# A change to a kernel

A Trainium2 kernel in Tile. Each change is traced through the code before it is run; then its result is given, and at the end why.

## The inputs

From the reference program:

~~~python
D_MODEL = 1024
BATCH = 1
SEQ = 512
DEPTH = 2
N_MIXERS = 2
N_A = (DEPTH + 1) // 2
N_B = DEPTH // 2
HG_HEAD_DIM = 128
HG_HEADS = D_MODEL // HG_HEAD_DIM
HG_DIM = HG_HEADS * HG_HEAD_DIM
HG_CHUNK = 64
D_INNER = 2 * D_MODEL
SSM_HEAD_DIM = 64
SSM_HEADS = D_INNER // SSM_HEAD_DIM
SSM_GROUPS = 8
SSM_HPG = SSM_HEADS // SSM_GROUPS
SSM_STATE = 128
SSM_CONV = 5
SSD_CHUNK = 128
GN = SSM_GROUPS * SSM_STATE
CONV_DIM = D_INNER + 2 * GN
B_PROJ = 2 * D_INNER + 2 * GN + 2 * SSM_HEADS
D_FF = ((8 * D_MODEL // 3 + 255) // 256) * 256
FFN_CONV = 3
EPS = 1e-6
kernel_name = "hgrn2_mamba2_convglu_bidir_hybrid"
_first_inputs = setup_inputs
_narrow_inputs = setup_inputs
~~~

The reference program's inputs, by name, type and shape:

~~~text
x: float32 [1, 512, 1024]
norm1_w: float32 [2, 1024]
norm2_w: float32 [2, 1024]
a_w_in: float32 [1, 1024, 5120]
a_lb_logits: float32 [3, 1024]
a_norm_w: float32 [1, 128]
a_w_out: float32 [1, 1024, 1024]
b_w_in: float32 [1, 1024, 6208]
b_conv_w: float32 [1, 5, 4096]
b_conv_b: float32 [1, 4096]
b_dt_bias: float32 [1, 2, 32]
b_a_log: float32 [1, 2, 32]
b_d_skip: float32 [1, 32]
b_norm_w: float32 [1, 2048]
b_w_out: float32 [1, 2048, 1024]
ffn_w_in: float32 [2, 1024, 5632]
ffn_conv_w: float32 [2, 3, 2816]
ffn_conv_b: float32 [2, 2816]
ffn_w_out: float32 [2, 2816, 1024]
final_norm_w: float32 [1024]
~~~

## The kernel

This version passes the check below. Parts that the changes do not touch are left out, as marked.

~~~python
# ... lines 1 to 3 stand in the diff
from concourse import mybir
from concourse._compat import with_exitstack
from concourse.masks import make_identity
F32 = mybir.dt.float32
F32R = mybir.dt.float32r
I32 = mybir.dt.int32
U8 = mybir.dt.uint8
AF = mybir.ActivationFunctionType
ALU = mybir.AluOpType
PSUM = bass.MemoryType.PSUM
DRAM = bass.MemoryType.DRAM
P = 128
T = 512
NB = T // P
D = 1024
ND = D // P
EPS = 1e-6
HGH = 8
DI = 2048
NG = 8
# ... lines 24 to 29 stand in the diff
    return bass.AP(tensor=ap.tensor, offset=ap.offset + offset, ap=[ap.ap[0], *dims])
@with_exitstack
def tile_trunk(ctx: ExitStack, tc: tile.TileContext, x, norm1_w, norm2_w, a_w_in, a_lb_logits, a_norm_w, a_w_out,
               b_w_in, b_conv_w, b_conv_b, b_dt_bias, b_a_log, b_d_skip, b_norm_w, b_w_out,
               ffn_w_in, ffn_conv_w, ffn_conv_b, ffn_w_out, final_norm_w, out):
    nc = tc.nc
    V, A, G, PE = nc.vector, nc.scalar, nc.gpsimd, nc.tensor
    cst = ctx.enter_context(tc.tile_pool(name="cst", bufs=1))
    wp = ctx.enter_context(tc.tile_pool(name="wp", bufs=2))
    ps = ctx.enter_context(tc.tile_pool(name="ps", bufs=3, space=PSUM))
    dram = ctx.enter_context(tc.tile_pool(name="dram", bufs=1, space=DRAM))
    def proj_ps():
        return ps.tile([P, T], F32, tag="pp", name="pp", bufs=3)
    def misc_ps():
        return ps.tile([P, T], F32, tag="pm", name="pm", bufs=5)
    ident = cst.tile([P, P], F32, name="ident")
    make_identity(nc, ident)
# ... lines 47 to 50 left out
    h = [cst.tile([P, T], F32, name=f"h{d}") for d in range(ND)]
    uhi = [cst.tile([P, T], F32R, name=f"uhi{d}") for d in range(ND)]
    ulo = [cst.tile([P, T], F32R, name=f"ulo{d}") for d in range(ND)]
    rbc = cst.tile([P, T], F32, name="rbc")
    ssum = cst.tile([P, T], F32, name="ssum")
    rtok = cst.tile([P, NB], F32, name="rtok")
    xp_ctx = ExitStack()
    xpool = xp_ctx.enter_context(tc.tile_pool(name="inp", bufs=1, reuse_waits="tile"))
    xt = xpool.tile([P, 4, NB, 256], F32, name="xt")
    for c in range(4):
        nc.sync.dma_start(xt[:, c], x[0, :, c * 256:(c + 1) * 256].rearrange("(b p) f -> p b f", p=P))
    masks = {}
    colp = cst.tile([P, 4, P], F32, name="colp")
    with tc.tile_pool(name="init", bufs=1, reuse_waits="tile") as ip:
        rows = ip.tile([P, 4, P], F32, name="rows")
        def rowload(g, r, src):
            n = src.shape[0]
            nc.scalar.dma_start(rows[r:r + n, g, :], src)
            return (g, r)
        W_N1 = rowload(0, 0, norm1_w.rearrange("l (d p) -> (l d) p", p=P))
        W_N2 = rowload(0, 16, norm2_w.rearrange("l (d p) -> (l d) p", p=P))
        W_FN = rowload(0, 32, final_norm_w.rearrange("(d p) -> d p", p=P))
# ... lines 73 to 82 left out
        for g, n in enumerate((113, 128, 98, 110)):
            pt = misc_ps()
            PE.transpose(pt[:, :n], rows[:n, g, :], ident[:n, :n])
            V.tensor_copy(colp[:, g, :n], pt[:, :n])
        def col(w, i):
            return colp[:, w[0], w[1] + i:w[1] + i + 1]
# ... lines 89 to 98 left out
        for i, l in enumerate((l0, l1, l2)):
            V.tensor_tensor(lex[:, i, :], l, lmx, ALU.subtract)
        A.activation(fl(lex), fl(lex), AF.Exp)
        V.tensor_tensor(lsm, lex[:, 0, :], lex[:, 1, :], ALU.add)
        V.tensor_tensor(lsm, lsm, lex[:, 2, :], ALU.add)
        V.reciprocal(lsm, lsm)
        V.tensor_tensor(lb, lex[:, 0, :], lsm, ALU.mult)
        V.tensor_scalar(olb, lb, -1.0, 1.0, ALU.mult, ALU.add)
# ... lines 107 to 109 left out
        G.iota(ti, pattern=[[1, P]], base=0, channel_multiplier=0)
        xf = ip.tile([P, P], F32, name="xf")
        ge = ip.tile([P, P], F32, name="ge")
        mU = cst.tile([P, P], U8, name="mU")
        V.tensor_tensor(mU, si, ti, ALU.is_le)
        V.tensor_tensor(si, si, ti, ALU.bitwise_xor)
        V.tensor_copy(xf, si)
        masks[0] = cst.tile([P, P], U8, name="m0")
        V.tensor_scalar(masks[0], xf, 0.0, None, ALU.is_equal)
        for m in (2, 4, 8, 16, 32):
            masks[m] = cst.tile([P, P], U8, name=f"m{m}")
            V.tensor_scalar(ge, xf, float(m), None, ALU.is_ge)
            V.scalar_tensor_tensor(masks[m], xf, float(2 * m), ge, ALU.is_lt, ALU.mult)
    def pv(p):
# ... lines 124 to 158 stand in the diff
    def weave(fill, jobs):
        todo = sorted(((t, i) for i, (_, times) in enumerate(jobs) for t in times), reverse=True)
        t = 0.0
        for c in fill:
            t += c
            while todo and todo[-1][0] <= t:
                next(jobs[todo.pop()[1]][0], None)
        while todo:
            next(jobs[todo.pop()[1]][0], None)
    def even(a, b, n):
        return [a + (b - a) * i / n for i in range(n)]
    def run(g):
# ... lines 171 to 179 stand in the diff
        else:
            sq = tmp.tile([P, T], F32, tag="pr", name="sq", bufs=2)
            A.activation(sq, h[d], AF.Square)
            V.tensor_tensor(ssum, ssum, sq, ALU.add)
    def stats(tmp, bc=True):
# ... lines 185 to 192 stand in the diff
            for b in range(NB):
                V.tensor_scalar(dg[:, b * P:(b + 1) * P], ident, rtok[:, b:b + 1], None, ALU.mult)
# ... lines 195 to 230 stand in the diff
        ylo = [pool.tile([P, T], F32R, name=f"ylo{i}") for i in range(HGH)]
        def t2k(tag, bufs, name=None):
            return pool.tile([P, T], F32, tag=tag, name=name or tag, bufs=bufs)
# ... lines 234 to 244 stand in the diff
                A.activation(s, t, AF.Sigmoid)
# ... lines 246 to 276 stand in the diff
                t = t2k("pr", 2)
                V.tensor_tensor(t, p, rbc, ALU.mult)
                s = t2k("sg_", 1)
                A.activation(s, t, AF.Sigmoid)
                g.append(t2k("g", 3))
                V.tensor_tensor(g[i], t, s, ALU.mult)
        def mix(hd):
            q, F, v, g = heads[hd]
            i = hd % 2
            KF, QB, QF, KB = range(4)
            kq = pool.tile([P, 4, T], F32, tag="kq", name="kq", bufs=2)
            A.activation(kq[:, KF, :], F[:, 0, :], AF.Copy, scale=-1.0, bias=1.0)
            A.activation(kq[:, KB, :], F[:, 1, :], AF.Copy, scale=-1.0, bias=1.0)
            V.tensor_tensor(kq[:, QF, :], q, F[:, 0, :], ALU.mult)
            V.tensor_tensor(kq[:, QB, :], q, F[:, 1, :], ALU.mult)
            at0, at1 = t2k("at0", 2), t2k("at1", 1)
            at2 = pool.tile([P, NB, 256], F32, tag="at2", name="at2", bufs=1)
            diag = pv(at0)
# ... lines 295 to 298 left out
            ks = t2k("km", 2)
            V.tensor_tensor(ks, kq[:, KF, :], kq[:, KB, :], ALU.add)
            p0 = misc_ps()
            for b in range(NB):
                bs = slice(b * P, b * P + P)
                PE.matmul(p0[:, bs], ks[:, bs], q[:, bs], start=True, stop=True)
            yield
            tot = F
            m = 1
            while m < P:
                n2 = T // (2 * m)
                if m < 64:
                    km = t2k("km", 2)
                    A.copy(km.rearrange("p (a b c) -> p a b c", b=2, c=m),
                           view(kq, 0, [[2 * m, n2], [3 * T + m, 2], [1, m]]))
                    pl = misc_ps()
                    for b in range(NB):
                        bs = slice(b * P, b * P + P)
                        qm = view(kq, T + b * P, [[2 * m, P // (2 * m)], [T + m, 2], [1, m]])
                        PE.matmul(pl[:, bs], km[:, bs], qm, start=True, stop=True)
                    if m == 1:
                        A.copy(diag, pv(pl))
                        V.copy_predicated(diag, bmask(masks[0]), pv(p0))
                    else:
                        V.copy_predicated(diag, bmask(masks[m]), pv(pl))
                else:
                    pl = misc_ps()
                    for b in range(NB):
                        PE.matmul(pl[0:64, b * P + 64:b * P + 128], kq[:, KF, b * P:b * P + 64],
                                  kq[:, QF, b * P + 64:b * P + 128], start=True, stop=True)
                        PE.matmul(pl[64:128, b * P:b * P + 64], kq[:, KB, b * P + 64:b * P + 128],
                                  kq[:, QB, b * P:b * P + 64], start=True, stop=True)
                    A.copy(pv(at0[0:64])[:, :, 64:128], pv(pl[0:64])[:, :, 64:128])
                    A.copy(pv(at0[64:128])[:, :, 0:64], pv(pl[64:128])[:, :, 0:64])
                w = T // m
                def tv(half):
                    return view(tot, half, [[w, 2], [2, n2], [0, m]])
                qk2 = view(kq, QF * T + m, [[T, 2], [2 * m, n2], [1, m]])
                kq1 = view(kq, 0, [[T, 2], [2 * m, n2], [1, m]])
# ... lines 338 to 340 left out
                V.tensor_tensor(nt, view(tot, 0, [[w, 2], [2, n2]]), view(tot, 1, [[w, 2], [2, n2]]), ALU.mult)
                tot = nt
                m *= 2
                yield
            pl = misc_ps()
            for s in range(NB):
                t = s ^ 1
                a, c = (KF, QF) if s < t else (KB, QB)
                PE.matmul(pl[:, s * P:(s + 1) * P], kq[:, a, s * P:(s + 1) * P], kq[:, c, t * P:(t + 1) * P],
                          start=True, stop=True)
            A.copy(at1, pl)
            yield
            for off, tb in ((QF * T + 3 * P, 2), (0, 1)):
                e = view(kq, off, [[T, 2], [1, P]])
                V.tensor_tensor(e, e, view(tot, tb, [[NB, 2], [0, P]]), ALU.mult)
            for half in range(2):
                pl = misc_ps()
                a, c = ((KF, QF), (KB, QB))[half]
                o = 256 * (1 - half)
                for b in range(2):
                    s = 2 * half + b
                    PE.matmul(pl[:, b * 256:(b + 1) * 256], kq[:, a, s * P:(s + 1) * P], kq[:, c, o:o + 256],
                              start=True, stop=True)
                A.copy(fl(at2[:, 2 * half:2 * half + 2, :]), pl)
                yield
            po = misc_ps()
            for t in range(NB):
                for s in range(NB):
                    PE.matmul(po[:, t * P:(t + 1) * P], at(s, t), v[:, s, i * P:(i + 1) * P],
                              start=s == 0, stop=s == NB - 1)
            on = t2k("on", 1)
            ss = pool.tile([P, NB], F32, tag="ss", name="ss", bufs=2)
            for t in range(NB):
                A.activation(on[:, t * P:(t + 1) * P], po[:, t * P:(t + 1) * P], AF.Square, accum_out=ss[:, t:t + 1])
            V.tensor_scalar(ss, ss, 1.0 / P, EPS, ALU.mult, ALU.add)
            rs = pool.tile([P, NB], F32, tag="rs", name="rs", bufs=2)
            G.tensor_tensor(rs, ss, nhalf, ALU.pow)
            for t in range(NB):
                A.activation(on[:, t * P:(t + 1) * P], po[:, t * P:(t + 1) * P], AF.Copy, scale=rs[:, t:t + 1])
            yield
            pt = misc_ps()
            for t in range(NB):
                PE.transpose(pt[:, t * P:(t + 1) * P], on[:, t * P:(t + 1) * P], ident)
            y = t2k("y", 1)
            V.scalar_tensor_tensor(y, pt, col(W_AN, 0), g[i], ALU.mult, ALU.mult)
            A.copy(yhi[hd], y)
            V.tensor_tensor(ylo[hd], y, yhi[hd].bitcast(F32), ALU.subtract)
            yield
# ... lines 389 to 447 stand in the diff
            return pool.tile([P, T], F32, tag=tag, name=tag, bufs=bufs)
        col_t = pool.tile([P, NB, NR], F32, name="col_t")
        ec_t = pool.tile([P, NB, NR], F32, name="ec_t")
        dec_t = pool.tile([P, NB, NR], F32, name="dec_t")
        dt_t = pool.tile([P, NB, NR], F32, name="dt_t")
        al_b = pool.tile([P, NR, NB], F32, name="al_b")
        dsk = pool.tile([P, NH], F32, name="dsk")
# ... lines 455 to 514 stand in the diff
            V.memset(t[:, T + 2:T + 4], 0.0)
        def conv(p, i, ch, tag, bufs):
            t = xp[i % 2]
            V.tensor_tensor(t[:, 2:T + 2], p, rbc, ALU.mult)
            c = t2k(tag, bufs)
            A.activation(c, t[:, 0:T], AF.Identity, scale=convcol(0, ch), bias=col(W_CB, ch))
            for k in range(1, 5):
# ... lines 522 to 543 stand in the diff
                z.append(t2k("sz", 2))
                for b in range(2):
                    bs = slice(b * 256, (b + 1) * 256)
                    A.activation(z[c][:, bs], p[:, bs], AF.Silu, scale=rtok[:, 2 * c + b:2 * c + b + 1])
        def h4(ap):
            return ap.rearrange("p n (h e) -> p n h e", e=64)
        def mix(g):
            sb, sc, sx0, sx1, z = groups[g]
            hs = 4 * g
            b_t = pool.tile([P, NB, P], F32, tag="bt", name="bt", bufs=1)
            pt = misc_ps()
            for b in range(NB):
                PE.transpose(pt[:, b * P:(b + 1) * P], sb[:, b * P:(b + 1) * P], ident)
            A.copy(fl(b_t), pt)
            pcb = misc_ps()
            for b in range(NB):
                bs = slice(b * P, (b + 1) * P)
                PE.matmul(pcb[:, bs], sb[:, bs], sc[:, bs], start=True, stop=True)
            cb = t2k("cb", 1)
            A.copy(cb, pcb)
            yield
            x_t = pool.tile([P, NB, 256], F32, tag="xt", name="xt", bufs=1)
            for c in range(2):
                pt = misc_ps()
                for b in range(2):
                    for i, sx in enumerate((sx0, sx1)):
                        o = b * 256 + i * P
                        tb = 2 * c + b
                        PE.transpose(pt[:, o:o + P], sx[:, tb * P:(tb + 1) * P], ident)
                A.copy(fl(x_t[:, 2 * c:2 * c + 2, :]), pt)
            yield
            def hv(t, c0, n, dr):
                return t[:, c0:c0 + n, dr * NH + hs:dr * NH + hs + 4].unsqueeze(3).to_broadcast([P, n, 4, 64])
            xds = []
            for dr in range(2):
                xd = pool.tile([P, 3, 256], F32, tag="xd", name="xd", bufs=2)
                V.tensor_tensor(h4(xd), h4(x_t[:, dr:dr + 3, :]), hv(dec_t, dr, 3, dr), ALU.mult)
                xds.append(xd)
            hin = []
            for dr in range(2):
                yield
# ... lines 585 to 593 stand in the diff
                        prev = order[n - 1]
                        r0 = dr * NH + hs
                        e = al_b[:, r0:r0 + 4, dr + c].unsqueeze(2).to_broadcast([P, 4, 64])
                        V.tensor_tensor(hi[:, c, :].rearrange("p (h e) -> p h e", e=64),
                                        hi[:, prev, :].rearrange("p (h e) -> p h e", e=64), e, ALU.mult)
                        V.tensor_tensor(hi[:, c, :], hi[:, c, :], dst, ALU.add)
                hin.append(hi)
            cd = pool.tile([P, NB], F32, tag="cd", name="cd", bufs=2)
            th = t2k("th", 1)
            for b in range(NB):
                bs = slice(b * P, (b + 1) * P)
                V.scalar_tensor_tensor(th[:, bs], cb[:, bs], 1.0, ident, ALU.mult, ALU.mult, accum_out=cd[:, b:b + 1])
            dx = pool.tile([P, NB, 4], F32, tag="dx", name="dx", bufs=2)
            V.tensor_tensor(dx, dt_t[:, :, NH + hs:NH + hs + 4], cd.unsqueeze(2).to_broadcast([P, NB, 4]), ALU.mult)
            V.tensor_tensor(dx, dx, dsk[:, hs:hs + 4].unsqueeze(1).to_broadcast([P, NB, 4]), ALU.add)
            y = pool.tile([P, NB, 256], F32, tag="y", name="y", bufs=1)
            V.tensor_tensor(h4(y), h4(x_t), dx.unsqueeze(3).to_broadcast([P, NB, 4, 64]), ALU.mult)
            py = [misc_ps(), misc_ps()]
            for j in range(4):
                hd = hs + j
                e2 = []
                for dr in range(2):
                    r = t2k("R", 4)
                    nc.sync.dma_start(r, ac_d[dr * NH + hd:dr * NH + hd + 1, :].to_broadcast([P, T]))
                    e = t2k(f"E{dr}", 2)
                    for b in range(NB):
                        bs = slice(b * P, (b + 1) * P)
                        A.activation(e[:, bs], r[:, bs], AF.Identity, bias=col_t[:, b, dr * NH + hd:dr * NH + hd + 1])
                    e2.append(e)
                V.copy_predicated(pv(e2[1]), bmask(mU), pv(e2[0]))
                w = e2[0]
                A.activation(e2[1], e2[1], AF.Exp)
                V.tensor_tensor(w, e2[1], cb, ALU.mult)
                yield
                for b in range(NB):
                    o = (b % 2) * 256 + j * 64
                    PE.matmul(py[b // 2][:, o:o + 64], w[:, b * P:(b + 1) * P], x_t[:, b, j * 64:(j + 1) * 64],
                              start=True, stop=True)
                dr, c0 = j // 2, 2 * (j % 2)
                cs = [c for c in range(c0, c0 + 2) if (c > 0 if dr == 0 else c < NB - 1)]
                po = misc_ps()
                for i, c in enumerate(cs):
                    PE.matmul(po[:, i * 256:(i + 1) * 256], sc[:, c * P:(c + 1) * P],
                              hin[dr][:, c - 1 if dr == 0 else c, :], start=True, stop=True)
                k = len(cs)
                t = t2k("pr", 2)
                tv = t.rearrange("p (n f) -> p n f", f=256)[:, 0:k, :]
                V.tensor_tensor(h4(tv), h4(po.rearrange("p (n f) -> p n f", f=256)[:, 0:k, :]),
                                hv(ec_t, cs[0], k, dr), ALU.mult)
                V.tensor_tensor(y[:, cs[0]:cs[0] + k, :], y[:, cs[0]:cs[0] + k, :], tv, ALU.add)
            ss = pool.tile([P, NB], F32, tag="ss", name="ss", bufs=2)
            for c in range(2):
                yv = fl(y[:, 2 * c:2 * c + 2, :])
                V.tensor_tensor(yv, yv, py[c], ALU.add)
                V.tensor_tensor(yv, yv, z[c], ALU.mult)
                for b in range(2):
                    bs = slice(b * 256, (b + 1) * 256)
                    A.activation(z[c][:, bs], yv[:, bs], AF.Square, accum_out=ss[:, 2 * c + b:2 * c + b + 1])
            V.tensor_scalar(ss, ss, 1.0 / 256, EPS, ALU.mult, ALU.add)
            rs = pool.tile([P, NB], F32, tag="rs", name="rs", bufs=2)
            G.tensor_tensor(rs, ss, nhalf, ALU.pow)
            for b in range(NB):
                A.activation(y[:, b, :], y[:, b, :], AF.Copy, scale=rs[:, b:b + 1])
            yield
            yield
            yield
            yield
            yhi, ylo = [], []
            for i in range(2):
                yhi.append(pool.tile([P, T], F32R, tag="yh", name="yh", bufs=6))
                ylo.append(pool.tile([P, T], F32R, tag="yl", name="yl", bufs=6))
                pt = misc_ps()
                for b in range(NB):
                    PE.transpose(pt[:, b * P:(b + 1) * P], y[:, b, i * P:(i + 1) * P], ident)
                n = col(W_BN, 2 * g + i)
                A.activation(yhi[i], pt, AF.Copy, scale=n)
                V.scalar_tensor_tensor(ylo[i], pt, n, yhi[i].bitcast(F32), ALU.mult, ALU.subtract)
            ys[g] = (yhi, ylo)
# ... lines 672 to 678 stand in the diff
                yield from proj_group(g)
                if 2 <= g < 6:
                    if g % 2 == 0:
                        part = out_part(g - 2, g, None)
                    for c in part:
                        yield c
                        left[g] -= c
                        if left[g] <= 0:
                            break
# ... lines 688 to 718 stand in the diff
_OUTS = [((1, 512, 1024), 'float32')]
def kernel(**inputs):
    import numpy as _np
    import concourse.bacc as _bacc
    import concourse.tile as _tile
    from concourse import mybir as _mybir
    from concourse.bass_utils import run_bass_kernel_spmd as _run
    nc = _bacc.Bacc("TRN2", target_bir_lowering=False, num_devices=1)
    arrays, args = {}, []
    for name in _INS:
        a = _np.ascontiguousarray(inputs[name])
        arrays[f"in_{name}_dram"] = a
        args.append(nc.dram_tensor(f"in_{name}_dram", a.shape, _mybir.dt.from_np(a.dtype), kind="ExternalInput").ap())
    for i, (shape, dtype) in enumerate(_OUTS):
        dt = _mybir.dt.from_np(_np.dtype(dtype))
        args.append(nc.dram_tensor(f"out_{i}_dram", shape, dt, kind="ExternalOutput").ap())
# ... lines 735 to 737 left out
    got = tuple(r.results[0][f"out_{i}_dram"] for i in range(len(_OUTS)))
    return got[0]
~~~

## The check

Each version is built for the chip and then run in the instruction-level simulator with its race detector on. The run must end, and the outputs must be finite and agree with the reference within bounds. A version can fail by a data race, a semaphore race, a deadlock, NaN or inf, wrong values, a read of memory that it has not written, or a refusal by the build. The simulator fills memory that was never written with NaN and refuses most reads of bytes that still belong to an earlier tile. Tile gives a tile its slot at its first write; tiles of one tag take their slots in the order in which the code first writes them, while other ready work may be reordered; a deadlock over slots is found when the kernel is built.

## Change 1, to the kernel above

~~~diff
--- before.py
+++ after.py
@@ -1,3 +1,4 @@
+from collections import deque
 from contextlib import ExitStack
 import concourse.bass as bass
 import concourse.tile as tile
@@ -24,6 +25,8 @@
 NH = 32
 DFF = 2816
 NFF = DFF // P
+FHALF = (12, 10)
+ARTANH = (0.11619523831039165, 0.1085165786592581, 0.14296291676788242, 0.19999850679099573, 0.33333333668798704)
 def fl(t):
     return t.rearrange("p a b -> p (a b)")
 def view(ap, offset, dims):
@@ -124,35 +127,58 @@
         return p.rearrange("p (a b) -> p a b", b=P)
     def bmask(m):
         return m.unsqueeze(1).to_broadcast([P, NB, P])
-    def slab(parts, nk):
-        whi = wp.tile([P, 8, 256], F32R, tag="whi", name="whi")
-        wlo = wp.tile([P, 8, 256], F32R, tag="wlo", name="wlo")
+    plan, ready = deque(), deque()
+    def want(key, parts, nk):
         for k0 in range(0, nk, 4):
-            k1 = min(nk, k0 + 4)
-            raw = wp.tile([P, 4, 256], F32, tag="raw", name="raw", bufs=3)
-            c0 = 0
-            for src in parts:
-                n = src.shape[1]
-                nc.sync.dma_start(raw[:, :k1 - k0, c0:c0 + n], src[k0 * P:k1 * P].rearrange("(k p) c -> p k c", p=P))
-                c0 += n
-            r = raw[:, :k1 - k0, :c0]
-            A.copy(whi[:, k0:k1, :c0], r)
-            V.tensor_tensor(wlo[:, k0:k1, :c0], r, whi[:, k0:k1, :c0].bitcast(F32), ALU.subtract)
-        return whi, wlo
+            plan.append((key, [x[k0 * P:min(nk, k0 + 4) * P] for x in parts]))
+    def want_out(key, w_out, k0, nk):
+        for c in range(4):
+            want((key, c), [w_out[k0 * P:(k0 + nk) * P, c * 256:(c + 1) * 256]], nk)
+    def piece(parts):
+        nk = parts[0].shape[0] // P
+        raw = wp.tile([P, 4, 256], F32, tag="raw", name="raw", bufs=3)
+        c0 = 0
+        for src in parts:
+            n = src.shape[1]
+            nc.sync.dma_start(raw[:, :nk, c0:c0 + n], src.rearrange("(k p) c -> p k c", p=P))
+            c0 += n
+        hi = wp.tile([P, 4, 256], F32R, tag="whi", name="whi", bufs=4)
+        lo = wp.tile([P, 4, 256], F32R, tag="wlo", name="wlo", bufs=4)
+        r = raw[:, :nk, :c0]
+        A.copy(hi[:, :nk, :c0], r)
+        V.tensor_tensor(lo[:, :nk, :c0], r, hi[:, :nk, :c0].bitcast(F32), ALU.subtract)
+        return hi, lo
+    def take(key, ahead=2):
+        got = []
+        while (ready or plan) and (ready[0][0] if ready else plan[0][0]) == key:
+            if not ready:
+                k, parts = plan.popleft()
+                ready.append((k, piece(parts)))
+            got.append(ready.popleft()[1])
+        assert got, key
+        while plan and len(ready) < ahead:
+            k, parts = plan.popleft()
+            ready.append((k, piece(parts)))
+        def part(i, k, c0, n=P):
+            return got[k // 4][i][:, k % 4, c0:c0 + n]
+        return part
     def mm3(dst, lhi, llo, rhi, rlo, start, stop):
         PE.matmul(dst, lhi, rhi, start=start, stop=False)
         PE.matmul(dst, lhi, rlo, start=False, stop=False)
         PE.matmul(dst, llo, rhi, start=False, stop=stop)
     def proj_ch(p, w, c0):
+        yield from proj_chs([(p, w, c0)])
+    def proj_chs(ps):
         for k in range(ND):
-            mm3(p, w[0][:, k, c0:c0 + P], w[1][:, k, c0:c0 + P], uhi[k], ulo[k], k == 0, k == ND - 1)
+            for p, w, c0 in ps:
+                mm3(p, w(0, k, c0), w(1, k, c0), uhi[k], ulo[k], k == 0, k == ND - 1)
             if k % 2:
-                yield 2
+                yield 2 * len(ps)
     def proj_tok(p, w, blks):
         for i, b in enumerate(blks):
             bs = slice(b * P, b * P + P)
             for k in range(ND):
-                mm3(p[:, i * 256:(i + 1) * 256], uhi[k][:, bs], ulo[k][:, bs], w[0][:, k, :], w[1][:, k, :],
+                mm3(p[:, i * 256:(i + 1) * 256], uhi[k][:, bs], ulo[k][:, bs], w(0, k, 0, 256), w(1, k, 0, 256),
                     k == 0, k == ND - 1)
                 if k % 4 == 3:
                     yield 2
@@ -171,9 +197,11 @@
         for _ in g:
             pass
     def prep(d, w, tmp):
+        split(d, w)
+        squares(d, tmp)
+    def split(d, w):
         A.activation(uhi[d], h[d], AF.Copy, scale=col(w, d))
         V.scalar_tensor_tensor(ulo[d], h[d], col(w, d), uhi[d].bitcast(F32), ALU.mult, ALU.subtract)
-        squares(d, tmp)
     def squares(d, tmp):
         if d == 0:
             A.activation(ssum, h[d], AF.Square)
@@ -185,8 +213,10 @@
         pst = misc_ps()
         for b in range(NB):
             PE.matmul(pst[:, b:b + 1], ssum[:, b * P:(b + 1) * P], ones[:, 0:1], start=True, stop=True)
+        scales(tmp, pst[:, 0:NB], bc)
+    def scales(tmp, sums, bc=True):
         ms = tmp.tile([P, NB], F32, tag="ms", name="ms", bufs=2)
-        V.tensor_scalar(ms, pst[:, 0:NB], 1.0 / D, EPS, ALU.mult, ALU.add)
+        V.tensor_scalar(ms, sums, 1.0 / D, EPS, ALU.mult, ALU.add)
         G.tensor_tensor(rtok, ms, nhalf, ALU.pow)
         if bc:
             dg = tmp.tile([P, T], F32, tag="pr", name="dg", bufs=2)
@@ -195,36 +225,66 @@
             pb = misc_ps()
             PE.matmul(pb, ones, dg, start=True, stop=True)
             A.copy(rbc, pb)
-    def out_proj(w_out, k0, yhi, ylo, after):
+    def out_proj(key, yhi, ylo, after):
         nk = len(yhi)
         for c in range(4):
-            ws = []
-            for s in range(0, nk, 8):
-                n = min(8, nk - s)
-                r = (k0 + s) * P
-                ws.append((slab([w_out[r:r + n * P, c * 256:(c + 1) * 256]], n), s, n))
+            w = take((key, c))
             for i in range(2):
                 d = 2 * c + i
                 p = proj_ps()
-                for (whi, wlo), s, n in ws:
-                    for k in range(n):
-                        mm3(p, whi[:, k, i * P:(i + 1) * P], wlo[:, k, i * P:(i + 1) * P], yhi[s + k], ylo[s + k],
-                            s + k == 0, s + k == nk - 1)
-                        if k % 2:
-                            yield 2
+                for k in range(nk):
+                    mm3(p, w(0, k, i * P), w(1, k, i * P), yhi[k], ylo[k], k == 0, k == nk - 1)
+                    if k % 2:
+                        yield 2
                 V.tensor_tensor(h[d], h[d], p, ALU.add)
                 if after is not None:
                     after(d)
+    w_in = a_w_in[0]
+    for j in range(HGH // 2):
+        for i in range(5):
+            want(("a", j, i), [w_in[:, 1024 * i + 256 * j:1024 * i + 256 * (j + 1)]], ND)
+    want_out("ao0", a_w_out[0], 0, 6)
+    want_out("ao1", a_w_out[0], 6, 2)
+    def want_ffn(l):
+        w_in, f = ffn_w_in[l], 0
+        for n in FHALF:
+            for f0 in range(f, f + n, 2):
+                want((l, "g", f0), [w_in[:, f0 * P:f0 * P + 256]], ND)
+                want((l, "v", f0), [w_in[:, DFF + f0 * P:DFF + f0 * P + 256]], ND)
+            want_out((l, f), ffn_w_out[l], f, n)
+            f += n
+    want_ffn(0)
+    w_in = b_w_in[0]
+    for g in range(NG):
+        want(("bc", g), [w_in[:, 4096 + P * g:4096 + P * (g + 1)], w_in[:, 5120 + P * g:5120 + P * (g + 1)]], ND)
+        if g == 0:
+            want("dt", [w_in[:, 6208 - P:6208]], ND)
+        want(("x", g), [w_in[:, 2048 + 256 * g:2048 + 256 * (g + 1)]], ND)
+        want(("z", g), [w_in[:, 256 * g:256 * (g + 1)]], ND)
+        if 2 <= g < 6:
+            for c in ((0, 1), (2, 3))[g % 2]:
+                k = g - 2 - g % 2
+                want((("bo", k), c), [b_w_out[0][2 * k * P:(2 * k + 4) * P, c * 256:(c + 1) * 256]], 4)
+    want_out(("bo", 4), b_w_out[0], 8, 4)
+    want_out(("bo", 6), b_w_out[0], 12, 2)
+    want_out(("bo", 7), b_w_out[0], 14, 2)
+    want_ffn(1)
     for d in range(ND):
         px = misc_ps()
         for b in range(NB):
             PE.transpose(px[:, b * P:(b + 1) * P], xt[:, d // 2, b, (d % 2) * P:(d % 2 + 1) * P], ident)
         V.tensor_copy(h[d], px)
-        prep(d, W_N1, xpool)
-    stats(xpool)
+        split(d, W_N1)
+    sq = xpool.tile([P, 256], F32, name="sq")
+    sqs = xpool.tile([P, 4, NB], F32, name="sqs")
+    for c in range(4):
+        for b in range(NB):
+            A.activation(sq, xt[:, c, b, :], AF.Square, accum_out=sqs[:, c, b:b + 1])
+    for c in range(1, 4):
+        V.tensor_tensor(sqs[:, 0, :], sqs[:, 0, :], sqs[:, c, :], ALU.add)
+    scales(xpool, sqs[:, 0, :])
     xp_ctx.close()
     def hgrn2():
-        w_in = a_w_in[0]
         st = ExitStack()
         pool = st.enter_context(tc.tile_pool(name="hg", bufs=1, reuse_waits="tile"))
         yhi = [pool.tile([P, T], F32R, name=f"yhi{i}") for i in range(HGH)]
@@ -234,11 +294,16 @@
         heads = {}
         def proj_pair(j):
             q, F = [], []
-            wq = slab([w_in[:, 256 * j:256 * (j + 1)]], 8)
-            wf = slab([w_in[:, 1024 + 256 * j:1024 + 256 * (j + 1)]], 8)
+            pq, pf = [proj_ps(), proj_ps()], [None, None]
+            wq = take(("a", j, 0))
+            if j == 0:
+                wf = take(("a", j, 1))
+                pf = [misc_ps(), misc_ps()]
+                yield from proj_chs([(pp, w, i * P) for pair, w in ((pq, wq), (pf, wf)) for i, pp in enumerate(pair)])
             for i in range(2):
-                p = proj_ps()
-                yield from proj_ch(p, wq, i * P)
+                p = pq[i]
+                if j > 0:
+                    yield from proj_ch(p, wq, i * P)
                 t = t2k("pr", 2)
                 V.tensor_tensor(t, p, rbc, ALU.mult)
                 s = t2k("sg_", 1)
@@ -246,31 +311,34 @@
                 q.append(t2k("q", 3))
                 V.tensor_tensor(q[i], t, s, ALU.mult)
                 F.append(pool.tile([P, 2, T], F32, tag="F", name="F", bufs=2))
-            def gate(i, dr, w):
-                p = proj_ps()
-                yield from proj_ch(p, w, i * P)
+            def gate(i, dr, w, p=None):
+                if p is None:
+                    p = proj_ps()
+                    yield from proj_ch(p, w, i * P)
                 t = t2k("pr", 2)
                 V.tensor_tensor(t, p, rbc, ALU.mult)
                 A.activation(t, t, AF.Sigmoid)
                 hd = 2 * j + i
                 V.tensor_scalar(F[i][:, dr, :], t, olb[:, hd:hd + 1], lb[:, hd:hd + 1], ALU.mult, ALU.add)
+            if j > 0:
+                wf = take(("a", j, 1))
             for i in range(2):
-                yield from gate(i, 0, wf)
-            wb = slab([w_in[:, 2048 + 256 * j:2048 + 256 * (j + 1)]], 8)
+                yield from gate(i, 0, wf, pf[i])
+            wb = take(("a", j, 2))
             for i in range(2):
                 yield from gate(i, 1, wb)
             g = []
             v = pool.tile([P, NB, 256], F32, tag="v", name="v", bufs=2)
             for i in range(2):
                 heads[2 * j + i] = (q[i], F[i], v, g)
-            wv = slab([w_in[:, 3072 + 256 * j:3072 + 256 * (j + 1)]], 8)
+            wv = take(("a", j, 3))
             for c in range(2):
                 p = proj_ps()
                 yield from proj_tok(p, wv, (2 * c, 2 * c + 1))
                 for b in range(2):
                     A.activation(v[:, 2 * c + b, :], p[:, b * 256:(b + 1) * 256], AF.Copy,
                                  scale=rtok[:, 2 * c + b:2 * c + b + 1])
-            wg = slab([w_in[:, 4096 + 256 * j:4096 + 256 * (j + 1)]], 8)
+            wg = take(("a", j, 4))
             for i in range(2):
                 p = proj_ps()
                 yield from proj_ch(p, wg, i * P)
@@ -389,59 +457,67 @@
         def fill():
             for j in range(HGH // 2):
                 yield from proj_pair(j)
-            yield from out_proj(a_w_out[0], 0, yhi[:6], ylo[:6], None)
+            yield from out_proj("ao0", yhi[:6], ylo[:6], None)
         jobs = [(mix(i), even(*w, 13)) for i, w in enumerate((
             (50, 128), (90, 168), (130, 208), (170, 248), (210, 284), (250, 316), (290, 336), (318, 352)))]
         with tc.manual_schedule(engines={mybir.EngineType.PE}):
             weave(fill(), jobs)
-        run(out_proj(a_w_out[0], 6, yhi[6:], ylo[6:], lambda d: prep(d, (W_N2[0], W_N2[1]), pool)))
+        run(out_proj("ao1", yhi[6:], ylo[6:], lambda d: prep(d, (W_N2[0], W_N2[1]), pool)))
         stats(pool)
         st.close()
     def ffn(l, after, fin):
         st = ExitStack()
         pool = st.enter_context(tc.tile_pool(name="ffn", bufs=1, reuse_waits="tile"))
-        w_in, w_out = ffn_w_in[l], ffn_w_out[l]
         gp = [pool.tile([P, T + 2], F32, name=f"gp{i}") for i in range(2)]
         for g in gp:
             V.memset(g[:, 0:1], 0.0)
             V.memset(g[:, T + 1:T + 2], 0.0)
-        def unit(f, wg, wv, i):
-            p = proj_ps()
-            run(proj_ch(p, wg, i * P))
+        def gate(f, p):
             g = gp[f % 2]
             V.tensor_tensor(g[:, 1:T + 1], p, rbc, ALU.mult)
             c = pool.tile([P, T], F32, tag="c", name="c", bufs=2)
             A.activation(c, g[:, 0:T], AF.Identity, scale=col(W_FW[l], f), bias=col(W_FB, l * NFF + f))
             for k in (1, 2):
                 V.scalar_tensor_tensor(c, g[:, k:k + T], col(W_FW[l], k * NFF + f), c, ALU.mult, ALU.add)
-            s = pool.tile([P, T], F32, tag="s", name="s", bufs=2)
+            s = pool.tile([P, T], F32, tag="s", name="s", bufs=3)
             A.activation(s, c, AF.Silu)
             V.tensor_tensor(s, s, rbc, ALU.mult)
-            p = proj_ps()
-            run(proj_ch(p, wv, i * P))
+            return s
+        def val(s, p):
             V.tensor_tensor(s, s, p, ALU.mult)
             yh = pool.tile([P, T], F32R, tag="yh", name="yh", bufs=13)
             yl = pool.tile([P, T], F32R, tag="yl", name="yl", bufs=13)
             A.copy(yh, s)
             V.tensor_tensor(yl, s, yh.bitcast(F32), ALU.subtract)
             return yh, yl
+        def proj(w, i):
+            p = proj_ps()
+            run(proj_ch(p, w, i * P))
+            return p
         f = 0
-        for n, aft in ((12, None), (10, lambda d: after(d, pool))):
+        for n, aft in zip(FHALF, (None, lambda d: after(d, pool))):
             ys = []
             f0 = f
             while f < f0 + n:
-                wg = slab([w_in[:, f * P:f * P + 256]], 8)
-                wv = slab([w_in[:, DFF + f * P:DFF + f * P + 256]], 8)
+                wg = take((l, "g", f))
+                if f == 0:
+                    wv = take((l, "v", f))
+                    pg, pv = [proj_ps(), proj_ps()], [misc_ps(), misc_ps()]
+                    run(proj_chs([(p, w, i * P) for pair, w in ((pg, wg), (pv, wv)) for i, p in enumerate(pair)]))
+                    gs = [gate(f + i, pg[i]) for i in range(2)]
+                else:
+                    gs = [gate(f + i, proj(wg, i)) for i in range(2)]
+                    wv = take((l, "v", f))
+                    pv = [None, None]
                 for i in range(2):
-                    ys.append(unit(f + i, wg, wv, i))
+                    ys.append(val(gs[i], proj(wv, i) if pv[i] is None else pv[i]))
                 f += 2
-            run(out_proj(w_out, f0, [y[0] for y in ys], [y[1] for y in ys], aft))
+            run(out_proj((l, f0), [y[0] for y in ys], [y[1] for y in ys], aft))
         fin(pool)
         st.close()
     def mamba():
         st = ExitStack()
         pool = st.enter_context(tc.tile_pool(name="mb", bufs=1, reuse_waits="tile"))
-        w_in = b_w_in[0]
         H0, H1 = 64, 128
         NR = 2 * NH
         def t2k(tag, bufs):
@@ -455,60 +531,6 @@
         ac_d = dram.tile([NR, T], F32, name="ac_d")
         al_d = dram.tile([NR, NB], F32, name="al_d")
         nc.gpsimd.dma_start(dsk, b_d_skip.to_broadcast([P, NH]))
-        wd = slab([w_in[:, 6208 - P:6208]], 8)
-        p = proj_ps()
-        run(proj_ch(p, wd, 0))
-        def r64(tag, bufs=2):
-            return t2k(tag, bufs)[H0:H1]
-        bias = pool.tile([P, 1], F32, name="dtb")[H0:H1]
-        alog = pool.tile([P, 1], F32, name="alog")[H0:H1]
-        nc.gpsimd.dma_start(bias, b_dt_bias[0].rearrange("a (b c) -> (a b) c", c=1))
-        nc.gpsimd.dma_start(alog, b_a_log[0].rearrange("a (b c) -> (a b) c", c=1))
-        na = pool.tile([P, 1], F32, name="na")[H0:H1]
-        A.activation(na, alog, AF.Exp)
-        V.tensor_scalar(na, na, -1.0, None, ALU.mult)
-        x1, e, s, s2, acc = r64("sx"), r64("sz"), r64("th", 1), r64("pr"), r64("cb", 1)
-        V.tensor_tensor(x1, p[H0:H1], rbc[H0:H1], ALU.mult)
-        V.tensor_scalar(x1, x1, bias, None, ALU.add)
-        A.activation(e, x1, AF.Abs)
-        A.activation(e, e, AF.Exp, scale=-1.0)
-        V.tensor_scalar(s, e, 2.0, None, ALU.add)
-        V.reciprocal(s, s)
-        V.tensor_tensor(s, s, e, ALU.mult)
-        V.tensor_tensor(s2, s, s, ALU.mult)
-        V.tensor_scalar(acc, s2, 1.0 / 19, None, ALU.mult)
-        for k in (17, 15, 13, 11, 9, 7, 5, 3):
-            V.scalar_tensor_tensor(acc, acc, 1.0 / k, s2, ALU.add, ALU.mult)
-        V.scalar_tensor_tensor(s, acc, 1.0, s, ALU.add, ALU.mult)
-        V.tensor_scalar(x1, x1, 0.0, None, ALU.max)
-        dt = r64("sc")
-        V.scalar_tensor_tensor(dt, s, 2.0, x1, ALU.mult, ALU.add)
-        la, cu, on = r64("E0"), r64("E1"), r64("R", 4)
-        V.tensor_scalar(la, dt, na, None, ALU.mult)
-        V.memset(on, 1.0)
-        V.tensor_scalar(e, dt, 1e-38, None, ALU.max)
-        A.activation(e, e, AF.Ln)
-        for b in range(NB):
-            bs = slice(b * P, (b + 1) * P)
-            V.tensor_tensor_scan(cu[0:NH, bs], on[0:NH, bs], la[0:NH, bs], 0.0, ALU.mult, ALU.add)
-            rev = [[-1, P]]
-            V.tensor_tensor_scan(view(cu[NH:NR], b * P + P - 1, rev), on[NH:NR, bs],
-                                 view(la[NH:NR], b * P + P - 1, rev), 0.0, ALU.mult, ALU.add)
-        al = pool.tile([P, NB], F32, name="al")[H0:H1]
-        V.tensor_copy(al[0:NH], view(cu[0:NH], P - 1, [[P, NB]]))
-        V.tensor_copy(al[NH:NR], view(cu[NH:NR], 0, [[P, NB]]))
-        nc.sync.dma_start(ac_d, cu)
-        nc.sync.dma_start(al_d, al)
-        nc.sync.dma_start(al_b, al_d.rearrange("(o a) b -> o a b", o=1).to_broadcast([P, NR, NB]))
-        V.tensor_tensor(e, e, cu, ALU.subtract)
-        for src, dst, fn in ((cu, ec_t, AF.Exp), (e, col_t, AF.Copy), (dt, dt_t, AF.Copy)):
-            pt = misc_ps()
-            for b in range(NB):
-                PE.transpose(pt[:, b * NR:(b + 1) * NR], src[:, b * P:(b + 1) * P], ident[H0:H1, H0:H1])
-            A.activation(fl(dst), pt[:, 0:NB * NR], fn)
-        V.tensor_tensor(dec_t, col_t, al_b.rearrange("p r b -> p b r"), ALU.add)
-        A.activation(fl(dec_t), fl(dec_t), AF.Exp)
-        A.activation(fl(al_b), fl(al_b), AF.Exp)
         xp = [pool.tile([P, T + 4], F32, name=f"xp{i}") for i in range(2)]
         for t in xp:
             V.memset(t[:, 0:2], 0.0)
@@ -522,22 +544,87 @@
                 V.scalar_tensor_tensor(c, t[:, k:k + T], convcol(k, ch), c, ALU.mult, ALU.add)
             A.activation(c, c, AF.Silu)
             return c
+        def r64(tag, bufs=2):
+            return t2k(tag, bufs)[H0:H1]
+        def steps(x1):
+            bias = pool.tile([P, 1], F32, name="dtb")[H0:H1]
+            alog = pool.tile([P, 1], F32, name="alog")[H0:H1]
+            nc.gpsimd.dma_start(bias, b_dt_bias[0].rearrange("a (b c) -> (a b) c", c=1))
+            nc.gpsimd.dma_start(alog, b_a_log[0].rearrange("a (b c) -> (a b) c", c=1))
+            na = pool.tile([P, 1], F32, name="na")[H0:H1]
+            A.activation(na, alog, AF.Exp)
+            V.tensor_scalar(na, na, -1.0, None, ALU.mult)
+            e, s, s2, acc = r64("sz"), r64("th", 1), r64("pr"), r64("E1")
+            V.tensor_scalar(x1, x1, bias, None, ALU.add)
+            A.activation(e, x1, AF.Abs)
+            A.activation(e, e, AF.Exp, scale=-1.0)
+            V.tensor_scalar(s, e, 2.0, None, ALU.add)
+            V.reciprocal(s, s)
+            V.tensor_tensor(s, s, e, ALU.mult)
+            V.tensor_tensor(s2, s, s, ALU.mult)
+            V.tensor_scalar(acc, s2, ARTANH[0], None, ALU.mult)
+            for k in ARTANH[1:]:
+                V.scalar_tensor_tensor(acc, acc, k, s2, ALU.add, ALU.mult)
+            V.scalar_tensor_tensor(s, acc, 1.0, s, ALU.add, ALU.mult)
+            V.tensor_scalar(x1, x1, 0.0, None, ALU.max)
+            dt = r64("E0")
+            V.scalar_tensor_tensor(dt, s, 2.0, x1, ALU.mult, ALU.add)
+            la, cu, on = r64("R", 4), r64("R", 4), r64("R", 4)
+            V.tensor_scalar(la, dt, na, None, ALU.mult)
+            V.memset(on, 1.0)
+            V.tensor_scalar(e, dt, 1e-38, None, ALU.max)
+            A.activation(e, e, AF.Ln)
+            for b in range(NB):
+                bs = slice(b * P, (b + 1) * P)
+                V.tensor_tensor_scan(cu[0:NH, bs], on[0:NH, bs], la[0:NH, bs], 0.0, ALU.mult, ALU.add)
+                rev = [[-1, P]]
+                V.tensor_tensor_scan(view(cu[NH:NR], b * P + P - 1, rev), on[NH:NR, bs],
+                                     view(la[NH:NR], b * P + P - 1, rev), 0.0, ALU.mult, ALU.add)
+            al = pool.tile([P, NB], F32, name="al")[H0:H1]
+            V.tensor_copy(al[0:NH], view(cu[0:NH], P - 1, [[P, NB]]))
+            V.tensor_copy(al[NH:NR], view(cu[NH:NR], 0, [[P, NB]]))
+            nc.sync.dma_start(ac_d, cu)
+            nc.sync.dma_start(al_d, al)
+            nc.sync.dma_start(al_b, al_d.rearrange("(o a) b -> o a b", o=1).to_broadcast([P, NR, NB]))
+            V.tensor_tensor(e, e, cu, ALU.subtract)
+            yield
+            for src, dst, fn in ((cu, ec_t, AF.Exp), (e, col_t, AF.Copy), (dt, dt_t, AF.Copy)):
+                pt = misc_ps()
+                for b in range(NB):
+                    PE.transpose(pt[:, b * NR:(b + 1) * NR], src[:, b * P:(b + 1) * P], ident[H0:H1, H0:H1])
+                A.activation(fl(dst), pt[:, 0:NB * NR], fn)
+            V.tensor_tensor(dec_t, col_t, al_b.rearrange("p r b -> p b r"), ALU.add)
+            A.activation(fl(dec_t), fl(dec_t), AF.Exp)
+            A.activation(fl(al_b), fl(al_b), AF.Exp)
         groups = {}
         def proj_group(g):
-            wbc = slab([w_in[:, 4096 + P * g:4096 + P * (g + 1)], w_in[:, 5120 + P * g:5120 + P * (g + 1)]], 8)
+            wbc = take(("bc", g))
             r = []
+            pd = None
             for i, (tag, bufs, ch) in enumerate((("sb", 1, 16 + g), ("sc", 2, 24 + g))):
                 p = proj_ps()
-                yield from proj_ch(p, wbc, i * P)
+                if g == 0 and i == 0:
+                    pd = proj_ps()
+                    wd = take("dt")
+                    yield from proj_chs([(p, wbc, 0), (pd, wd, 0)])
+                else:
+                    yield from proj_ch(p, wbc, i * P)
                 r.append(conv(p, i, ch, tag, bufs))
-            wx = slab([w_in[:, 2048 + 256 * g:2048 + 256 * (g + 1)]], 8)
+                if pd is not None and i == 0:
+                    x1 = r64("cb", 1)
+                    V.tensor_tensor(x1, pd[H0:H1], rbc[H0:H1], ALU.mult)
+            wx = take(("x", g))
             for i in range(2):
                 p = proj_ps()
                 yield from proj_ch(p, wx, i * P)
                 r.append(conv(p, i, 2 * g + i, "sx", 2))
+                if g == 0 and i == 0:
+                    step0 = steps(x1)
+                    next(step0)
+                    groups["steps"] = step0
             z = []
             groups[g] = (*r, z)
-            wz = slab([w_in[:, 256 * g:256 * (g + 1)]], 8)
+            wz = take(("z", g))
             for c in range(2):
                 p = proj_ps()
                 yield from proj_tok(p, wz, (2 * c, 2 * c + 1))
@@ -585,9 +672,11 @@
                 hi = pool.tile([P, 3, 256], F32, tag=f"hin{dr}", name="hin", bufs=1)
                 pa, pb = misc_ps(), misc_ps()
                 order = (0, 1, 2) if dr == 0 else (2, 1, 0)
+                dsts = (pa[:, 0:256], pa[:, 256:512], pb[:, 0:256])
+                for dst, c in zip(dsts, order):
+                    PE.matmul(dst, b_t[:, dr + c, :], xds[dr][:, c, :], start=True, stop=True)
                 for n, c in enumerate(order):
-                    dst = (pa[:, 0:256], pa[:, 256:512], pb[:, 0:256])[n]
-                    PE.matmul(dst, b_t[:, dr + c, :], xds[dr][:, c, :], start=True, stop=True)
+                    dst = dsts[n]
                     if n == 0:
                         A.copy(hi[:, c, :], dst)
                     else:
@@ -672,7 +761,7 @@
             yield
         ys = {}
         def out_part(g0, g1, after):
-            return out_proj(b_w_out[0], 2 * g0, [y for g in range(g0, g1) for y in ys[g][0]],
+            return out_proj(("bo", g0), [y for g in range(g0, g1) for y in ys[g][0]],
                             [y for g in range(g0, g1) for y in ys[g][1]], after)
         def fill():
             for g in range(NG):
@@ -688,31 +777,47 @@
             yield from out_part(4, 6, None)
             yield from out_part(6, 7, None)
         left = {2: 16, 3: 99, 4: 16, 5: 99}
-        jobs, t = [], 0
+        def step_columns():
+            run(groups["steps"])
+            yield
+        jobs, t = [(step_columns(), [56])], 8
         for g in range(NG):
-            jobs.append((mix(g), [t + o for o in (35, 42, 44, 48, 51, 56, 61, 66, 71, 74, 77, 80, 88)]))
+            late = 16 if g == 0 else 0
+            jobs.append((mix(g), [t + late + o for o in (35, 42, 44, 48, 51, 56, 61, 66, 71, 74, 77, 80, 88)]))
             t += 64 if 2 <= g < 6 else 48
         with tc.manual_schedule(engines={mybir.EngineType.PE}):
             weave(fill(), jobs)
         run(out_part(7, 8, lambda d: prep(d, (W_N2[0], W_N2[1] + 8), pool)))
         stats(pool)
         st.close()
+    ot = []
+    def out_tile(d, pool):
+        squares(d, pool)
+        A.activation(h[d], h[d], AF.Copy, scale=col(W_FN, d))
+        if d == 0:
+            ot.extend(misc_ps() for _ in range(NB))
+        if d < 4:
+            for b in range(NB):
+                PE.transpose(ot[b][:, d * P:(d + 1) * P], h[d][:, b * P:(b + 1) * P], ident)
     def final(pool):
+        ot.append(misc_ps())
+        ot.extend(proj_ps() for _ in range(3))
+        for d in range(4, ND):
+            for b in range(NB):
+                PE.transpose(ot[4 + b][:, (d - 4) * P:(d - 3) * P], h[d][:, b * P:(b + 1) * P], ident)
         stats(pool, bc=False)
-        for d in range(ND):
-            V.tensor_scalar(h[d], h[d], col(W_FN, d), None, ALU.mult)
-        for b in range(NB):
-            o = pool.tile([P, D], F32, tag="o", name="o", bufs=2)
-            for c in range(2):
-                pt = misc_ps()
-                for i in range(4):
-                    PE.transpose(pt[:, i * P:(i + 1) * P], h[4 * c + i][:, b * P:(b + 1) * P], ident)
-                A.activation(o[:, c * T:(c + 1) * T], pt, AF.Copy, scale=rtok[:, b:b + 1])
-            nc.sync.dma_start(out[0, b * P:(b + 1) * P, :], o)
+        for i, p in enumerate(ot):
+            o = pool.tile([P, T], F32, tag="o", name="o", bufs=8)
+            b = i % NB
+            if i % 2:
+                A.activation(o, p, AF.Copy, scale=rtok[:, b:b + 1])
+            else:
+                V.tensor_scalar(o, p, rtok[:, b:b + 1], None, ALU.mult)
+            nc.sync.dma_start(out[0, b * P:(b + 1) * P, i // NB * T:(i // NB + 1) * T], o)
     hgrn2()
     ffn(0, lambda d, pool: prep(d, (W_N1[0], W_N1[1] + 8), pool), stats)
     mamba()
-    ffn(1, squares, final)
+    ffn(1, out_tile, final)
 _INS = ['x', 'norm1_w', 'norm2_w', 'a_w_in', 'a_lb_logits', 'a_norm_w', 'a_w_out', 'b_w_in', 'b_conv_w', 'b_conv_b',
         'b_dt_bias', 'b_a_log', 'b_d_skip', 'b_norm_w', 'b_w_out', 'ffn_w_in', 'ffn_conv_w', 'ffn_conv_b',
         'ffn_w_out', 'final_norm_w']
~~~

### Trace

1. The diff, hunk by hunk.
 - Imports `deque`; adds `FHALF` and `ARTANH`.
 - `slab` becomes `want`/`piece`/`take`: tags `raw` 3, `whi` 4, `wlo` 4, with look-ahead 2. `proj_chs` interleaves several PSUM tiles.
 - `prep` is split into `split` and `squares`; `stats` is split, with `scales` as its tail.
 - `out_proj` takes by key; the weight plan is written out.
 - Start: squares are now taken from `xt` with `accum_out` into `sqs`.
 - hgrn2: pair 0 projects q and f together in 2 `pp` and 2 `pm` tiles.
 - ffn: `gate`/`val`, the first unit fused, `s` bufs 3.
 - mamba: the dt work moves into generator `steps`, with tags `cb`, `sz`, `th`, `pr`, `E0`, `E1`, `R`.
 - The `hin` matmuls are hoisted; job times shift.
 - Output: `out_tile`, `final`, list `ot`, tag `o` bufs 8.

2. Plan order against takes. hgrn2 wants ("a",j,0..4) and takes 0 to 4 in that order, then (("ao0"),c) and (("ao1"),c). For mamba, g=0 takes bc, dt, x, z, as planned. At g=2, `out_part(0,2)` uses key ("bo",0); each c yields 2 x 2 x 2 = 8, so `left[2]` = 16 stops it after c=1, before `take` for c=2. The plan places c=2,3 after z of g=3. At g=4, k = 4-2-0 = 2 gives rows 4P to 8P, matching y groups 2 and 3. ("bo",4), ("bo",6) and ("bo",7) start at blocks 8, 12 and 14 with 4, 2 and 2 blocks. Every assert finds its key.

3. Do weight slots lock? In pair 0, wq holds pieces 1-2 and wf pieces 3-4, and the second `take` emits pieces 5-6 before `proj_chs`. Piece 5 waits for piece 1, whose readers are the matmuls of `proj_chs`. Those need only pieces 1-4, and other ready work can pass the blocked copy, so no cycle arises. With nk = 12, three pieces plus two ahead make five; the fifth waits for matmuls that need only the first three. The slots drain.

4. Indices and bytes. `part` reads `got[k // 4][i][:, k % 4, ...]`: k=0 gives piece 0 row 0, k=5 piece 1 row 1, and k=9 in the nk=10 case piece 2 row 1, inside the 2 rows written. For dt, c0=0 with width P lies inside the 128 columns loaded. Weight space is 4 x 4 KiB per tag, equal to the old 2 x 8 KiB.

5. Start statistics. For each c and b, `accum_out=sqs[:, c, b:b + 1]` holds a token's sum over 256 features, because `xt` has tokens on partitions. Adding c=1..3 into c=0 gives [P, NB], the layout `pst[:, 0:NB]` had. All 16 columns are written before the sum.

6. Fused projections. Pair 0 holds 2 of 3 `pp` and 2 of 5 `pm` banks, each an accumulation group in its own bank, so `start` of one clears no other's written-bits, which the Trainium skill's PSUM page ties to bank and quadrant. In ffn, local `pv` shadows the helper, but ffn calls no helper `pv`.

7. mamba timing. Group 0 costs 48 + 8 = 56 and t starts at 8, so later groups keep their offsets. `groups["steps"]` is set at about 32 and `step_columns` runs at 56. `mix(0)` starts at 8+16+35 = 59, after `ec_t`, `col_t`, `dt_t` and `dec_t` are emitted. Tag `sz` (2): `e`, z[0], then z[1], which needs `e` released; the transposes of `e` are emitted at 56, before z[1] is written. `mix(1)` ends at 56+88 = 144, before `out_part(0,2)` at 152. The chain closes.

8. `ARTANH`: s is at most 1/3, so s2 is at most 1/9. Five terms beginning 1/3, 0.2, 0.143 give a close artanh, and `acc` ends multiplied by s2 as before.

9. `hin`: dsts are pa left, pa right and pb left, three single-matmul groups with start and stop. A later start clears bits but no data, and nothing accumulates afterwards. The readers follow.

10. The output path and its PSUM slots. `out_tile` at d=0 runs `ot.extend(misc_ps() for _ in range(NB))`: four `pm` tiles. Transposes for d=0..3 write ot[0..3]. In `final`, `ot.append(misc_ps())` makes a fifth, ot[4], and three `proj_ps()` make ot[5..7]. The loop `for d in range(4, ND)` writes `ot[4 + b]`, so b=0 first writes ot[4]. Tag `pm` has `bufs=5`, so all five slots are taken.

11. What frees one? The only readers of ot[0..4] are the final loop's `A.activation(o, p, AF.Copy, scale=rtok[:, b:b + 1])` and `V.tensor_scalar(o, p, rtok[:, b:b + 1], ...)`. Both read the `rtok` written by `G.tensor_tensor(rtok, ms, nhalf, ALU.pow)` inside `stats(pool, bc=False)`, called just before. `stats` opens with `pst = misc_ps()` and its matmuls write it: the sixth `pm` tile.

12. Can the order escape? Could `pst` be written before ot[4]? First writes of one tag keep code order, and the ot[4] transposes stand before `stats`. `bc=False` skips the `pb` tile, not `pst`. Thus `pst` waits for a release among ot[0..4], that release waits for the scaled copies, those wait for `rtok`, `rtok` for `ms`, and `ms` for `pst`. The cycle is closed and independent of timing. The `pp` slots cannot help, being a different tag.

13. Weighing. Steps 2 to 9 close. Step 12 is a slot cycle certain on every schedule, and the build is expected to find it before any value is computed. The forecast is a deadlock over the `pm` slots in `final`.

Verdict before the run: it deadlocks (chance of passing: 4 in 100).

### Result

The version deadlocked.

~~~text
DeadlockException: Deadlock detected!
Tile pm_12997 (needed by I-12998, InstMatmult from kernel.py::215) is waiting for a slot of tag 'pm' (without tag= or offset=, a tile's tag is its name) of pool 'ps' (bufs=5); all of that tag's slots are held by pm_12663, pm_12664, pm_12665, pm_12666, pm_12977.
If the tiles on a line above must be live at the same time, raise bufs= for their tag or give some of them another tag.
  line 840, in kernel: with _tile.TileContext(nc) as tc:
~~~

## Trying a fix

Steps 10 to 12 found it: pm_12997 is `pst` in `stats`; pm_12663 to pm_12666 are ot[0..3], and pm_12977 is ot[4]. They fill bufs=5. The repair tried here lets `pst` be written and read before ot[4] is first written.

~~~diff
--- before.py
+++ after.py
@@ -801,4 +801,5 @@
                 PE.transpose(ot[b][:, d * P:(d + 1) * P], h[d][:, b * P:(b + 1) * P], ident)
     def final(pool):
+        stats(pool, bc=False)
         ot.append(misc_ps())
         ot.extend(proj_ps() for _ in range(3))
@@ -806,5 +807,4 @@
             for b in range(NB):
                 PE.transpose(ot[4 + b][:, (d - 4) * P:(d - 3) * P], h[d][:, b * P:(b + 1) * P], ident)
-        stats(pool, bc=False)
         for i, p in enumerate(ot):
             o = pool.tile([P, T], F32, tag="o", name="o", bufs=8)
~~~

With `stats` first, `pst` takes the fifth `pm` slot beside ot[0..3]. Its one reader, the `ms` instruction, waits for no output tile, so the slot comes free for ot[4]. Inputs stay the same: all eight `squares` calls precede `final`. The peak is still five `pm` and three `pp` tiles. The remaining risk is a fault hidden by the deadlock, such as a value error elsewhere in the large change. Chance of passing: 88 in 100.

The patched version passed the check.

The run confirms that no slot cycle, wrong value or SBUF shortfall stops this version in the check; it was not run on a chip. The patch cures the fault. It gives up writing the last transposes ahead of `stats`: ot[4] now waits for `pst` to be read, while the `pp` tiles ot[5] to ot[7] need not. This repair is not the only one: `pst` could also take a `pp` slot, if it were written and read before the last of ot[5] to ot[7] is first written. Raising `bufs` is not open, since 5 `pm` and 3 `pp` tiles of one bank each already fill the eight banks of PSUM. No other printed place shows the same slip. No hunk was tested alone.

## Why change 1 failed

The deciding rule is the check's text: tiles of one tag are first written in code order, so the scheduler may not move `pst` ahead of ot[4]. Before the change, `final` called `stats(pool, bc=False)` first and took each `pt` tile afterwards. By then `rtok` depended on no later `pm` tile, and each `pt` was copied out within its own turn of the loop.

On a chip. The build stops while the instructions are being ordered, so no program exists and nothing reaches a chip.

The trace in hindsight. The forecast of a deadlock was right, and steps 10 to 12 decided it. They hold: four tiles plus ot[4] fill the tag, and the sixth closes the cycle through `rtok`.

The patched version keeps the lines of steps 2 to 9. Its pass agrees with what they concluded on the plan order, the weight slots, the `sz` slots and the `ARTANH` values, within the check's bounds.

To carry over. When a change keeps tiles of a tag live, in PSUM or in SBUF, until a value computed later is ready, count the tag's slots at each first write in code order, including any scratch tile of the same tag that the code computing that value takes.
